# A change to a kernel

A Trainium2 kernel in raw Bass. Each change is traced through the code before it is run; then its result is given, and at the end why.

## The inputs

From the reference program:

~~~python
D_MODEL = 1024
BATCH = 1
SEQ = 1024
DEPTH = 1
GRID_W = 64
CTX_LEN = 256
HY_WIDTH = 512
HY_ORDER = 2
HY_COLS = (HY_ORDER + 1) * HY_WIDTH
S5_WIDTH = 512
S5_GROUP = 16
S5_GROUPS = S5_WIDTH // S5_GROUP
S5_STATE = 64
MIX_WIDTH = HY_WIDTH + S5_WIDTH
IN_COLS = HY_COLS + S5_WIDTH
SHORT_CONV = 3
POS_EMB_DIM = 33
FILTER_WIDTH = 64
FILTER_OUT = HY_ORDER * 2 * HY_WIDTH
DECAY_FAST = 0.3
DECAY_SLOW = 1.5
DECAY_TARGET = 1e-2
N_EXPERTS = 16
EXPERT_FF = 2816
CAPACITY_FACTOR = 2
N_MOD = 6
NORM_EPS = 1e-6
kernel_name = "hybrid_hyena_s5_ec_dit_block"
~~~

The reference program's inputs, by name, type and shape:

~~~text
x: float32 [1, 1024, 1024]
c: float32 [1, 1024]
ctx: float32 [1, 256, 1024]
c_ctx: float32 [1024]
mod_w: float32 [1, 1024, 6144]
mod_b: float32 [1, 6144]
norm1_g: float32 [1, 1024]
norm2_g: float32 [1, 1024]
w_in: float32 [1, 1024, 2048]
w_out: float32 [1, 1024, 1024]
conv_w: float32 [1, 3, 1536]
conv_b: float32 [1, 1536]
hy_w1: float32 [1, 33, 64]
hy_b1: float32 [1, 64]
hy_freq: float32 [1, 2, 64]
hy_w2: float32 [1, 64, 64]
hy_b2: float32 [1, 64]
hy_w3: float32 [1, 64, 2048]
hy_b3: float32 [1, 2048]
hy_bias: float32 [1, 2, 512]
s5_lam_re: float32 [1, 2, 32, 64]
s5_lam_im: float32 [1, 2, 32, 64]
s5_log_step: float32 [1, 2, 32]
s5_b_re: float32 [1, 2, 32, 64, 16]
s5_b_im: float32 [1, 2, 32, 64, 16]
s5_c_re: float32 [1, 2, 32, 16, 64]
s5_c_im: float32 [1, 2, 32, 16, 64]
s5_d: float32 [1, 512]
s5_glu_w: float32 [1, 512, 512]
s5_glu_b: float32 [1, 512]
router_w: float32 [1, 1024, 16]
ex_w_gate: float32 [1, 16, 1024, 2816]
ex_w_up: float32 [1, 16, 1024, 2816]
ex_w_down: float32 [1, 16, 2816, 1024]
final_g: float32 [1024]
~~~

## The kernel

This version passes the check below. Parts that the changes do not touch are left out, as marked.

~~~python
import math
from contextlib import ExitStack
import concourse.bass as bass
# ... lines 4 to 9 stand in the diff
ACT = mybir.ActivationFunctionType
AX = mybir.AxisListType
P = 128
D = 1024
SEQ = 1024
CTX = 256
TOK = CTX + SEQ
KD = D // P
GRID = 64
HY = 512
HQ = HY // P
S5W = 512
NG, NP, NH = 32, 64, 16
PAIRS = NG // 2
T = 8
CH = TOK // T
# ... lines 26 to 28 left out
NE, FF, CAP = 16, 2816, 128
HALF = SEQ // 2
FEATS, FW = 33, 64
# ... lines 32 to 34 left out
NEXP = 2 * (T + 1)
# ... lines 36 to 38 left out
def shape_constants():
# ... lines 40 to 42 left out
    def tiles(m):
# ... lines 44 to 62 left out
    out["decay"] = np.ascontiguousarray(np.exp(-np.outer(tt, deltas)).reshape(8, P, HY).transpose(1, 0, 2)).astype(np.float32)
    steps = np.concatenate([np.arange(T + 1), np.arange(T, -1, -1), np.arange(CH)])
    out["steps"] = np.tile(steps.astype(np.float32), (P, 1))
    out["identity"] = np.eye(P, dtype=np.float32)
    return out
class Links:
    def __init__(self, eng, sem):
        self.eng, self.sem, self.n = eng, sem, 0
    def __call__(self, ins):
        self.n += 1
        ins.then_inc(self.sem, 1)
        self.eng.wait_ge(self.sem, self.n)
def bcast(ap, shape):
    return ap.unsqueeze(len(shape) - 1).to_broadcast(shape)
# ... lines 77 to 82 stand in the diff
        kb = 256
        def at(first, n, start=0):
            return a[:, (start + first) * kb:(start + first) * kb + n * kb]
        self.at = at
# ... lines 87 to 90 left out
        self.h_t = at(48, 40).rearrange("p (k t) -> p k t", k=KD)
        self.spec = at(88, 32).rearrange("p (a f c) -> p a f c", a=4, f=4)
        self.ring = at(120, 32).rearrange("p (s n) -> p s n", s=4)
        self.tmp = at(152, 24)
        self.bc = at(176, 20).rearrange("p (b n) -> p b n", b=5)
        small = at(196, 8)
        self.cols = small[:, 0:NROWS]
        self.mod_cols = small[:, 80:112].rearrange("p (j w) -> p j w", w=2)
        self.ident = small[:, 128:256]
        self.ones = small[:, 256:384]
        self.rstd = small[:, 384:400]
        self.inv_col = small[:, 400:404]
        self.scale1 = small[:, 404:420].rearrange("p (w k) -> p w k", w=2)
        self.gate_t = small[:, 420:436]
        self.idx_t = small[:, 436:452].bitcast(I32)
        self.idx_now = small[:, 452:453].bitcast(U32)
        self.silu_c = small[:, 460:476]
        self.inv_row = small[:, 512:1024]
        self.small = small
        self.extra = small[:, 1024:2048]
        self.G1, self.A2, self.SH2, self.G2, self.FG = range(5)
# ... lines 112 to 119 stand in the diff
    def end_stage(self):
        if self.stage_sems:
            self.nc.clear_and_free_semaphores(self.stage_sems)
            self.nc.all_engine_barrier()
        self.stage_sems = []
def modulation(k):
    nc, ps = k.nc, k.ps
    rows = k.tmp[0:NROWS, 0:P]
    mod_rows = k.tmp[0:2, 128:128 + 2 * D]
    bias = k.tmp[:, 2304:2304 + 2 * 512].rearrange("p (b n) -> p b n", b=2)
    wbuf = k.at(120, 32).rearrange("p (s k n) -> p s k n", s=2, k=KD)
    wmod = k.i["mod_w"].rearrange("l (k p) n -> p (l k) n", p=P)
    norm2 = k.tmp[:, 3400:3400 + D]
    loaded, ready, turned, silu, wgot = k.sem("m_rows"), k.sem("m_const"), k.sem("m_turned"), k.sem("m_silu"), [k.sem(f"m_w{s}") for s in range(2)]
    bgot = [k.sem(f"m_b{s}") for s in range(2)]
    mm, ev, tr, rows_in, own, zeroed = k.sem("m_mm"), k.sem("m_ev"), k.sem("m_tr"), k.sem("m_bc"), k.sem("m_own"), k.sem("m_zero")
    NCH = 6 * D // 512
    with nc.Block() as block:
        @block.sync
        def _(sp):
            def rows_of(name, ap):
                r, n = ROWS[name]
                sp.dma_start(rows[r:r + n, :], ap).then_inc(loaded, 16)
# ... lines 143 to 149 left out
            sp.dma_start(k.ident, k.c["identity"]).then_inc(loaded, 16)
# ... lines 151 to 157 left out
        def _(pool):
            nc.gpsimd.memset(k.ones, 1.0).then_inc(ready, 1)
            nc.gpsimd.memset(k.spec, 0.0).then_inc(ready, 1)
            pool.dma_start(norm2, k.i["norm2_g"].to_broadcast([P, D])).then_inc(rows_in, 16)
            pool.dma_start(k.bc[:, k.FG, :], k.i["final_g"].rearrange("(a n) -> a n", a=1).to_broadcast([P, D])).then_inc(rows_in, 16)
# ... lines 163 to 166 left out
        def _(pe):
            pe.wait_ge(loaded, 128)
            nc.tensor.transpose(ps[:, 7, 0:NROWS], rows, k.ident[0:NROWS, 0:NROWS]).then_inc(turned, 1)
            pe.wait_ge(silu, 1)
# ... lines 171 to 187 left out
        def _(act):
            act.wait_ge(turned, 1)
            nc.scalar.activation(k.silu_c, ps[:, 7, 0:16], ACT.Silu).then_inc(silu, 1)
        @block.vector
        def _(dve):
            link = Links(dve, own)
            dve.wait_ge(turned, 1)
            dve.wait_ge(silu, 1)
            link(nc.vector.tensor_copy(k.cols, ps[:, 7, 0:NROWS]))
            for n in range(NCH):
# ... lines 198 to 202 left out
                else:
                    which, h = divmod(n - 4, 2)
# ... lines 205 to 214 left out
def projection(k):
    nc, ps = k.nc, k.ps
# ... lines 217 to 220 left out
    got, ss, own_v, own_s, norm, tr, ev, tdone = k.sem("p_x"), k.sem("p_ss"), k.sem("p_dve"), k.sem("p_act"), k.sem("p_norm"), k.sem("p_tr"), k.sem("p_ev"), k.sem("p_sqrt")
    got3 = [k.sem(f"p_x{s}") for s in range(3)]
    with nc.Block() as block:
        @block.sync
        def _(sp):
            for n in range(NT):
                if n >= 3:
                    sp.wait_ge(norm, n - 2)
                src = k.i["ctx"][0, n * P:(n + 1) * P, :] if n < 2 else k.i["x"][0, (n - 2) * P:(n - 1) * P, :]
# ... lines 230 to 277 left out
    with nc.Block() as block:
# ... lines 279 to 315 left out
        def _(dve):
# ... lines 317 to 324 left out
            for q in range(HQ):
# ... lines 326 to 333 left out
                nc.vector.tensor_copy(o[:, :, CCH:CH], z).then_inc(conv, 1)
    tr, ev = k.sem("v_tr"), k.sem("v_ev")
    with nc.Block() as block:
        @block.tensor
        def _(pe):
            for n in range(16):
                which, j = n % 2, n // 2
                if n >= 4:
                    pe.wait_ge(ev, n - 3)
                for q in range(HQ):
                    src = z_t[:, which * HQ + q, :].rearrange("p (t r) -> p r t", r=2)[:, j // 4, (j % 4) * P:(j % 4 + 1) * P]
# ... lines 345 to 347 left out
        def _(dve):
            for n in range(16):
                which, j = n % 2, n // 2
# ... lines 351 to 355 left out
def filters(k, order):
    nc, ps = k.nc, k.ps
    tag = f"f{order}_"
    sd = k.greg.rearrange("p (w j c) -> p w j c", w=2, j=8)
    w1 = k.tmp[0:FEATS, 0:FW]
    w2 = k.tmp[0:FW, 64:128]
    vec = k.tmp[0:FW, 128:136]
    feats = k.at(120, 4)[0:FEATS, :]
    w3 = k.at(124, 8)[0:FW, 0:2 * HY]
    b3 = k.at(128, 4)[0:1, :]
# ... lines 366 to 382 stand in the diff
            n = 0
            for ap, src in ((w1, k.i["hy_w1"][0]), (w2, k.i["hy_w2"][0]), (feats, k.c["feats_t"]),
                            (vec[:, 0:1], k.i["hy_b1"].rearrange("l n -> n l")), (vec[:, 1:2], k.i["hy_b2"].rearrange("l n -> n l")),
                            (vec[:, 2:3], k.i["hy_freq"][0, 0:1].rearrange("l n -> n l")), (vec[:, 3:4], k.i["hy_freq"][0, 1:2].rearrange("l n -> n l")),
                            (w3, k.i["hy_w3"][0, :, order * 2 * HY:(order + 1) * 2 * HY]), (b3, k.i["hy_b3"][:, order * 2 * HY:(order + 1) * 2 * HY]),
                            (decay, k.c["decay"]), (hyb, k.i["hy_bias"][0, order:order + 1, :])):
                sp.dma_start(ap, src).then_inc(loaded, 16)
            sp.wait_ge(loaded, 11 * 16)
        @block.tensor
        def _(pe):
            pe.wait_ge(loaded, 11 * 16)
            for layer in range(2):
                for h in range(2):
                    if layer:
                        pe.wait_ge(sine, 1)
                        nc.tensor.matmul(ps[0:FW, 2 + h, :], w2, hid[2][:, h * 512:(h + 1) * 512], start=True, stop=True).then_inc(mm, 1)
                    else:
                        nc.tensor.matmul(ps[0:FW, h, :], w1, feats[:, h * 512:(h + 1) * 512], start=True, stop=True).then_inc(mm, 1)
# ... lines 401 to 415 left out
        def _(pool):
            for j in range(8):
                pool.wait_ge(absd, j + 1)
                if j == 0:
                    nc.gpsimd.tensor_tensor(acc, ab[:, 0, 0, :], ab[:, 0, 1, :], ALU.add).then_inc(pss, 1)
                    pool.wait_ge(pss, 1)
                else:
                    for w in range(2):
                        nc.gpsimd.tensor_tensor(acc, acc, ab[:, j % 2, w, :], ALU.add).then_inc(pss, 1)
                        pool.wait_ge(pss, 2 * j + w)
        @block.scalar
        def _(act):
# ... lines 428 to 430 left out
            for j in range(8):
# ... lines 432 to 434 left out
                nc.scalar.activation(ab[:, j % 2], fb[:, 2 * (j % 2):2 * (j % 2) + 2, :], ACT.Abs).then_inc(absd, 1)
        @block.vector
        def _(dve):
            link = Links(dve, own)
            dve.wait_ge(loaded, 11 * 16)
            link(nc.vector.tensor_scalar(vec[:, 4:6], vec[:, 2:4], INV_TURN, None, ALU.mult))
            for layer in range(2):
# ... lines 442 to 445 left out
                nc.vector.tensor_tensor(hid[1], hid[0], hid[1], ALU.subtract).then_inc(hready, 1)
            for j in range(8):
# ... lines 448 to 458 left out
                nc.vector.tensor_tensor(d, bw, fw, ALU.subtract).then_inc(kf, 1)
# ... lines 460 to 466 left out
    ring = [k.sem(tag + f"ring{s}") for s in range(4)]
    mm2, cp, own2, done = k.sem(tag + "mm2"), k.sem(tag + "cp"), k.sem(tag + "own2"), k.sem(tag + "done")
    half = k.tmp[:, 0:4 * HY].rearrange("p (b w c) -> p b w c", b=2, w=2)
    with nc.Block() as block:
# ... lines 471 to 486 left out
        def _(act):
            for f in range(4):
# ... lines 489 to 492 left out
                nc.scalar.activation(half[:, f % 2, 1, :], ps[:, 4 * (f % 2) + 3, :], ACT.Copy).then_inc(cp, 1)
        @block.vector
        def _(dve):
            for f in range(4):
# ... lines 497 to 502 left out
                nc.vector.tensor_tensor(k.spec[:, 3, f, :], so, ps[:, b + 2, :], ALU.subtract).then_inc(done, 1)
def long_conv(k, order):
    nc, ps = k.nc, k.ps
    tag = f"l{order}_"
    g = k.greg.rearrange("p (a f c) -> p a f c", a=4, f=4)
    ring = [k.sem(tag + f"ring{s}") for s in range(4)]
    half = k.at(152, 8).rearrange("p (b w c) -> p b w c", b=2, w=2)
    u = k.at(160, 16).rearrange("p (w c) -> p w c", w=8)
    mm, cp, own, done, inv, fin = k.sem(tag + "mm"), k.sem(tag + "cp"), k.sem(tag + "own"), k.sem(tag + "done"), k.sem(tag + "inv"), k.sem(tag + "fin")
    with nc.Block() as block:
        @block.sync
        def _(sp):
            for f in range(4):
                sp.dma_start(k.ring[:, f, :], k.c["dft_signal"][f].rearrange("p m k n -> p (m k n)")).then_inc(ring[f], 16)
            for i in range(4):
                sp.wait_ge(mm, i + 1)
                sp.dma_start(k.ring[:, i, :], k.c["dft_inverse"][i].rearrange("p k n -> p (k n)")).then_inc(ring[i], 16)
        @block.tensor
        def _(pe):
            for f in range(4):
                pe.wait_ge(ring[f], 16)
# ... lines 524 to 531 left out
            for n in range(8):
                par, tile = divmod(n, 4)
                if n % 4 == 0:
                    pe.wait_ge(ring[2 * par], 32)
                    pe.wait_ge(ring[2 * par + 1], 32)
# ... lines 537 to 546 left out
        def _(act):
            for f in range(4):
# ... lines 549 to 551 left out
                nc.scalar.activation(half[:, f % 2, 0, :], ps[:, 4 * (f % 2) + 1, :], ACT.Copy)
                nc.scalar.activation(half[:, f % 2, 1, :], ps[:, 4 * (f % 2) + 3, :], ACT.Copy).then_inc(cp, 1)
        @block.vector
        def _(dve):
            link = Links(dve, own)
            tt = nc.vector.tensor_tensor
            for f in range(4):
                dve.wait_ge(cp, f + 1)
                b = 4 * (f % 2)
                co, so = half[:, f % 2, 0, :], half[:, f % 2, 1, :]
                re, um, reb, umb = (u[:, i, :] for i in range(4))
                tt(re, ps[:, b, :], co, ALU.add)
# ... lines 564 to 570 stand in the diff
                    tt(t0, a, kre, ALU.mult)
                    tt(t1, m, kim, ALU.mult)
                    tt(t2, m, kre, ALU.mult)
                    link(tt(t3, a, kim, ALU.mult))
                    tt(a, t0, t1, ALU.add)
                    link(tt(m, t2, t3, ALU.subtract))
                tt(g[:, 0, f, :], re, umb, ALU.add)
                tt(g[:, 1, f, :], um, reb, ALU.add)
                tt(g[:, 2, f, :], re, umb, ALU.subtract)
                tt(g[:, 3, f, :], um, reb, ALU.subtract).then_inc(done, 1)
# ... lines 581 to 586 left out
                else:
                    o = k.x2t[:, tile, :].rearrange("p (t r) -> p r t", r=2)[:, par, :]
                    nc.vector.scalar_tensor_tensor(o, ps[:, n % 4, :], k.inv_col[:, tile:tile + 1], o, ALU.mult, ALU.mult).then_inc(fin, 1)
# ... lines 590 to 603 stand in the diff
    bre = k.at(48, 10).rearrange("p (c j) -> p c j", j=CH)
    bim = k.at(58, 10).rearrange("p (c j) -> p c j", j=CH)
    t1 = k.at(68, 10).rearrange("p (c j) -> p c j", j=CH)
    t2 = k.at(78, 10).rearrange("p (c j) -> p c j", j=CH)
# ... lines 608 to 611 left out
    uc = k.at(128, 10).rearrange("p (g j) -> p g j", j=CH)
    ys = k.at(138, 8).rearrange("p (g j) -> p g j", j=XCH)
    lw = k.at(146, 8)[0:32, 0:8 * 240].rearrange("p (a n) -> p a n", a=8)
    tmp = k.at(154, 22)
    pre = tmp[:, 0:576].rearrange("p (c e) -> p c e", e=NEXP)
# ... lines 617 to 635 stand in the diff
    cneg = par[:, 512:1024].rearrange("p (c h) -> p c h", c=NC)
    sc = [k.at(58 + 3 * i, 3)[:, 0:576].rearrange("p (c e) -> p c e", e=NEXP) for i in range(3)]
    sb = [k.at(70 + 2 * i, 2).rearrange("p (c h) -> p c h", c=NC) for i in range(2)]
    loaded, turned, own, aready, adone, pz, spread, bdz = (k.sem("s_" + n) for n in ("load", "turned", "own", "aready", "adone", "pz", "spread", "bdz"))
    with nc.Block() as block:
        @block.sync
        def _(sp):
            sp.dma_start(rows[0:32, :], k.i["s5_lam_re"].rearrange("l d (a w) p -> (l d a) (w p)", w=2)).then_inc(loaded, 16)
            sp.dma_start(rows[32:64, :], k.i["s5_lam_im"].rearrange("l d (a w) p -> (l d a) (w p)", w=2)).then_inc(loaded, 16)
            sp.dma_start(rows[64:96, 0:2], k.i["s5_log_step"].rearrange("l d (a w) -> (l d a) w", w=2)).then_inc(loaded, 16)
            sp.dma_start(step, k.c["steps"]).then_inc(loaded, 16)
            for r, name in enumerate(("s5_b_re", "s5_b_im")):
                for d in range(2):
                    sp.dma_start(braw[:, r, d * PAIRS:(d + 1) * PAIRS, :], k.i[name][0, d].rearrange("(a w) p h -> (w p) a h", w=2)).then_inc(loaded, 16)
            for r, name in enumerate(("s5_c_re", "s5_c_im")):
                for d in range(2):
                    for q in range(2):
                        for a in range(8):
                            src = k.i[name][0, d, 16 * q + 2 * a:16 * q + 2 * a + 2].rearrange("w h p -> h w p")
                            sp.dma_start(craw[16 * a:16 * a + 16, r, d, q, :].rearrange("h (w p) -> h w p", w=2), src).then_inc(loaded, 16)
# ... lines 656 to 660 left out
        def _(pe):
            pe.wait_ge(loaded, NL)
            pe.wait_ge(spread, 1)
            nc.tensor.transpose(ps[:, 0, 0:96], rows, k.ident[0:96, 0:96]).then_inc(turned, 1)
# ... lines 665 to 680 left out
        def _(dve):
            link = Links(dve, own)
            tt, ts = nc.vector.tensor_tensor, nc.vector.tensor_scalar
            dve.wait_ge(loaded, NL)
# ... lines 685 to 694 left out
            tt(sc[0], bcast(xr, [P, NC, NEXP]), e, ALU.mult).then_inc(aready, 1)
# ... lines 696 to 736 left out
def s5_half(k, hh, b):
    nc, ps = k.nc, k.ps
    cos, sin, dec, bre, bim, t1, t2, ep, et, ot, ll, uc, ys, lw = (b[n] for n in "cos sin dec bre bim t1 t2 ep et ot ll uc ys lw".split())
    pre, pim, bd, ct, cneg, bbar, step, tau8, r8 = (b[n] for n in "pre pim bd ct cneg bbar step tau8 r8".split())
    tag = f"h{hh}_"
    S = lambda n: k.sem(tag + n)
# ... lines 743 to 763 left out
    with nc.Block() as block:
        @block.sync
        def _(sp):
            src = k.z_u.rearrange("(g h) s j -> s h g j", h=NH)
            for s in range(T):
                sp.dma_start(uc[NH * s:NH * s + NH, :, :], src[s, :, 16 * hh:16 * hh + 16, :]).then_inc(ugot, 16)
# ... lines 770 to 774 left out
            sp.wait_ge(ugot, 128)
        @block.vector
# ... lines 777 to 784 stand in the diff
                r, d, a = i // 4, (i // 2) % 2, 4 * (i % 2)
                nc.vector.tensor_copy(et[:, r, d, a:a + 4, :], ps[:, i % 4, :].rearrange("p (a n) -> p a n", a=4)).then_inc(ev, 1)
# ... lines 787 to 819 left out
    with nc.Block() as block:
# ... lines 821 to 851 left out
        def _(act):
# ... lines 853 to 856 left out
            for c in range(16):
                act.wait_ge(smm, c + 1)
                nc.scalar.activation(bre[:, c, :], ps[:, c % 4, 0:CH], ACT.Copy)
                nc.scalar.activation(bim[:, c, :], ps[:, c % 4, CH:2 * CH], ACT.Copy).then_inc(sev, 1)
            for n in range(4):
                act.wait_ge(omm, n + 1)
                h4, w = divmod(n, 2)
                nc.scalar.activation(ys.rearrange("p (a w) j -> p w a j", w=2)[:, w, 4 * h4:4 * h4 + 4, :], ps[:, 4 + n, :].rearrange("p (g j) -> p g j", g=4), ACT.Copy).then_inc(oev, 1)
# ... lines 865 to 896 left out
        def _(sp):
            sp.wait_ge(oev, 4)
            dst = k.z_y.rearrange("(g h) t j -> t h g j", h=NH)
# ... lines 900 to 902 left out
def glu_and_out(k):
    nc, ps = k.nc, k.ps
# ... lines 905 to 908 left out
    sg = k.at(72, 8).rearrange("p (s n) -> p s n", s=4)
    wo = k.at(80, 32).rearrange("p (k n) -> p k n", k=KD)
    x2 = k.x2v
    loaded, pre, gel, mm, sig, fin, got, omm, own, xg, wgot = (k.sem("g_" + n) for n in ("load", "pre", "gelu", "mm", "sig", "fin", "got", "omm", "own", "x", "w"))
    with nc.Block() as block:
        @block.sync
        def _(sp):
            sp.dma_start(yl, k.z_y.rearrange("(q p) t j -> p q (t j)", p=P)).then_inc(loaded, 16)
            for q in range(4):
                sp.dma_start(ul[:, q, :].rearrange("p (t j) -> p t j", t=T), k.z_u[q * P:(q + 1) * P, :, CCH:CH]).then_inc(loaded, 16)
            sp.dma_start(gw, k.i["s5_glu_w"].rearrange("l (q p) n -> p (l q) n", p=P)).then_inc(wgot, 16)
            sp.dma_start(wo, k.i["w_out"].rearrange("l (q p) n -> p (l q) n", p=P)).then_inc(wgot, 16)
            sp.dma_start(x2, k.i["x"].rearrange("b (m p) n -> p (b m) n", p=P)).then_inc(xg, 16)
        @block.vector
        def _(dve):
            link = Links(dve, own)
            dve.wait_ge(loaded, 80)
# ... lines 926 to 928 left out
            for n in range(8):
# ... lines 930 to 933 left out
                nc.vector.tensor_tensor(o, sg[:, n % 4, :].rearrange("p (t j) -> p t j", t=4), a, ALU.mult).then_inc(fin, 1)
            dve.wait_ge(xg, 16)
            for n in range(16):
# ... lines 937 to 939 left out
                if n >= 4:
                    dve.wait_ge(got, n - 3)
# ... lines 942 to 944 left out
                nc.vector.tensor_tensor(x2[:, m, h * 512:(h + 1) * 512], x2[:, m, h * 512:(h + 1) * 512], t, ALU.add).then_inc(got, 1)
                dve.wait_ge(got, n + 1)
        @block.scalar
        def _(act):
# ... lines 949 to 952 left out
            for n in range(8):
# ... lines 954 to 957 left out
                nc.scalar.activation(sg[:, n % 4, :], ps[:, n % 4, :], ACT.Sigmoid, bias=k.cols[:, r + q:r + q + 1]).then_inc(sig, 1)
        @block.tensor
        def _(pe):
# ... lines 961 to 970 left out
            for n in range(16):
                m, h = divmod(n, 2)
                if n >= 4:
                    pe.wait_ge(got, n - 3)
                for kk in range(8):
                    src = (k.x2t if kk < 4 else y5)[:, kk % 4, m * P:(m + 1) * P]
                    last = nc.tensor.matmul(ps[:, 4 + n % 4, :], src, wo[:, kk, h * 512:(h + 1) * 512], start=kk == 0, stop=kk == 7)
                last.then_inc(omm, 1)
def route(k):
    nc, ps = k.nc, k.ps
    x2 = k.x2v
    h2 = k.at(0, 12).rearrange("p (s n) -> p s n", s=3)
    h2t = k.at(12, 8).rearrange("p (s n) -> p s n", s=2)
    sq = k.at(20, 4)
    rw = k.at(24, 1)[:, 0:128].rearrange("p (k e) -> p k e", k=KD)
    lg = k.at(25, 1)[:, 0:128].rearrange("p (m e) -> p m e", m=8)
    red = k.at(26, 1)[:, 0:32]
    aff = k.at(48, 4)[0:NE, :]
    vals = k.at(52, 1)[0:NE, 0:CAP]
    idx = k.at(53, 1)[0:NE, 0:CAP].bitcast(U32)
# ... lines 991 to 1005 stand in the diff
                if m:
                    act.wait_ge(ss, m)
                nc.scalar.activation(sq, x2[:, m, :], ACT.Square, accum_out=k.rstd[:, m:m + 1]).then_inc(ss, 1)
            act.wait_ge(mean, 1)
            nc.scalar.activation(k.rstd[:, 0:8], k.rstd[:, 0:8], ACT.Sqrt).then_inc(rt, 1)
            for m in range(8):
# ... lines 1012 to 1014 left out
                nc.scalar.activation(h2t[:, m % 2, :], ps[:, 2 * (m % 2):2 * (m % 2) + 2, :].rearrange("p b n -> p (b n)"), ACT.Copy).then_inc(tev, 1)
# ... lines 1016 to 1023 left out
        def _(pe):
            pe.wait_ge(loaded, 16)
# ... lines 1026 to 1038 left out
            last.then_inc(atr, 1)
            pe.wait_ge(ex, 3)
            nc.tensor.transpose(ps[:, 4, 0:NE], vals, k.ident[0:NE, 0:NE])
            nc.tensor.transpose(ps[:, 4, NE:2 * NE], idf, k.ident[0:NE, 0:NE]).then_inc(ftr, 1)
        @block.vector
        def _(dve):
# ... lines 1045 to 1047 left out
            nc.vector.tensor_scalar(r, r, 1.0 / D, EPS, ALU.mult, ALU.add).then_inc(mean, 1)
            dve.wait_ge(rt, 1)
            link(nc.vector.reciprocal(r, r))
            for m in range(8):
                if m >= 3:
                    dve.wait_ge(put[m % 3], 16 * (m // 3))
# ... lines 1054 to 1061 left out
            nc.vector.tensor_tensor(lg, z, bcast(mx, [P, 8, NE]), ALU.subtract).then_inc(ex, 1)
# ... lines 1063 to 1065 left out
            nc.vector.tensor_tensor(lg, lg, bcast(sm, [P, 8, NE]), ALU.mult).then_inc(ex, 1)
            dve.wait_ge(atr, 1)
            link(nc.vector.tensor_copy(aff, ps[0:NE, 5:7, :].rearrange("p b n -> p (b n)")))
            for i in range(CAP // 8):
                s = slice(8 * i, 8 * i + 8)
                link(nc.vector.max(vals[:, s], aff))
                nc.vector.max_index(idx[:, s], vals[:, s], aff)
                link(nc.vector.match_replace(aff, vals[:, s], aff, -1.0))
            nc.vector.tensor_copy(idf, idx).then_inc(ex, 1)
            dve.wait_ge(ftr, 1)
            nc.vector.tensor_copy(k.gate_t, ps[:, 4, 0:NE])
            link(nc.vector.tensor_copy(k.idx_t, ps[:, 4, NE:2 * NE]))
def experts(k):
    nc, ps = k.nc, k.ps
    W = 512
# ... lines 1081 to 1205 stand in the diff
    m_ = k.at(0, 32).rearrange("p (m n) -> p m n", m=8)
    sq = k.at(32, 4)
    loaded, add, ss, mean, rt, put, own = (k.sem("z_" + n) for n in ("load", "add", "ss", "mean", "sqrt", "put", "own"))
    outd = k.sem("z_out")
# ... lines 1210 to 1215 stand in the diff
                sp.dma_start(k.out[0, m * P:(m + 1) * P, :], m_[:, m, :]).then_inc(outd, 16)
            sp.wait_ge(outd, 128)
        @block.scalar
        def _(act):
            for m in range(8):
# ... lines 1221 to 1223 left out
                nc.scalar.activation(sq, x2[:, m, :], ACT.Square, accum_out=k.rstd[:, m:m + 1]).then_inc(ss, 1)
            act.wait_ge(mean, 1)
            nc.scalar.activation(k.rstd[:, 0:8], k.rstd[:, 0:8], ACT.Sqrt).then_inc(rt, 1)
# ... lines 1227 to 1233 stand in the diff
            dve.wait_ge(ss, 8)
            dve.wait_ge(add, 8)
            r = k.rstd[:, 0:8]
            nc.vector.tensor_scalar(r, r, 1.0 / D, EPS, ALU.mult, ALU.add).then_inc(mean, 1)
            dve.wait_ge(rt, 1)
            link(nc.vector.reciprocal(r, r))
            for m in range(8):
                nc.vector.scalar_tensor_tensor(m_[:, m, :], x2[:, m, :], k.rstd[:, m:m + 1], k.bc[:, k.FG, :], ALU.mult, ALU.mult).then_inc(put, 1)
# ... lines 1242 to 1272 left out
~~~

## The check

Each version is built for the chip and then run in the instruction-level simulator with its race detector on. The run must end, and the outputs must be finite and agree with the reference within bounds. A version can fail by a data race, a semaphore race, a deadlock, NaN or inf, wrong values, a read of memory that it has not written, or a refusal by the build. The simulator fills memory that was never written with NaN and refuses most reads of bytes that still belong to an earlier tile. The race detector takes semaphore waits and drains, with what follows from them, as order. Queue order serves between TensorE's matmuls and transposes, except in the row-tile case below; on another engine it does not order a compute instruction's write after an earlier compute instruction's read, whatever the distance. It also counts as data races, when nothing orders them, two engines on one PSUM bank and 32-partition quadrant, reads included; two matmuls from different row tiles of one tiling mode into one bank and quadrant; and two Pool instructions in which different Q7 cores both read or both write the same 16 partitions, the cores being counted from each operand's start partition. A wait on an engine's compute instruction covers its earlier compute instructions. Most reads of SBUF or PSUM bytes last written under another tensor's name are refused, padding included.

## Change 1, to the kernel above

~~~diff
--- before.py
+++ after.py
@@ -4,6 +4,7 @@
 import numpy as np
 from concourse import mybir
 F32 = mybir.dt.float32
+F32R = mybir.dt.float32r
 I32 = mybir.dt.int32
 U32 = mybir.dt.uint32
 ALU = mybir.AluOpType
@@ -77,6 +78,7 @@
 class Core:
     def __init__(self, nc, ctx, ins, consts, out):
         self.nc, self.ctx, self.i, self.c, self.out = nc, ctx, ins, consts, out
+        self.base = -(-nc.sbuf_base // 32) * 32
         self.arena = ctx.enter_context(nc.sbuf_tensor("arena", [P, 52224], F32))
         self.ps = ctx.enter_context(nc.psum_tensor("psum", [P, 8, 512], F32))
         a = self.arena
@@ -112,8 +114,11 @@
         self.z_u = nc.dram_tensor("scratch_u", (S5W, T, CH), F32).ap()
         self.z_y = nc.dram_tensor("scratch_y", (S5W, T, XCH), F32).ap()
         self.h2 = nc.dram_tensor("scratch_h2", (SEQ, D), F32).ap()
+        self.x2d = nc.dram_tensor("scratch_x2", (SEQ, D), F32).ap()
         self.moe = nc.dram_tensor("scratch_moe", (SEQ, D), F32).ap()
         self.stage_sems = []
+    def over(self, name, first, n, dtype=F32R):
+        return self.nc.alloc_sbuf_tensor_at(name, [P, n * 256], dtype, offset=self.base + first * 1024)[:, :]
     def sem(self, name):
         self.stage_sems.append(self.nc.alloc_semaphore(name=name))
         return self.stage_sems[-1]
@@ -366,17 +371,12 @@
     decay = k.at(132, 16).rearrange("p (j c) -> p j c", j=8)
     hid = [k.tmp[0:FW, 256 + i * SEQ:256 + (i + 1) * SEQ] for i in range(3)]
     fb = k.tmp[:, 3584:3584 + 4 * HY].rearrange("p (w c) -> p w c", w=4)
-    acc = k.at(170, 2)
-    hyb = k.at(172, 2)[0:1, :]
-    acc = k.tmp[:, 4608 + 1024:4608 + 1024 + HY]
-    fb = k.tmp[:, 3584:3584 + 4 * HY].rearrange("p (w c) -> p w c", w=4)
     hyb = k.extra[0:1, 0:HY]
     ab = k.at(64, 8).rearrange("p (b w c) -> p b w c", b=2, w=2)
     absd = k.sem(tag + "abs")
     acc = k.extra[:, HY:2 * HY]
     loaded, mm, sv, own, kf, pss, sine = k.sem(tag + "load"), k.sem(tag + "mm"), k.sem(tag + "scale"), k.sem(tag + "own"), k.sem(tag + "k"), k.sem(tag + "norm"), k.sem(tag + "sine")
     hready = k.sem(tag + "h")
-    wts = {"hy_w1": w1, "hy_w2": w2}
     with nc.Block() as block:
         @block.sync
         def _(sp):
@@ -564,7 +564,6 @@
                 tt(umb, ps[:, b, :], co, ALU.subtract)
                 tt(um, ps[:, b + 2, :], so, ALU.add)
                 link(tt(reb, ps[:, b + 2, :], so, ALU.subtract))
-                y = []
                 for bar, (a, m) in enumerate(((re, um), (reb, umb))):
                     kre, kim = k.spec[:, 2 * bar, f, :], k.spec[:, 2 * bar + 1, f, :]
                     t0, t1, t2, t3 = (u[:, 4 + i, :] for i in range(4))
@@ -590,14 +589,6 @@
 def s5(k):
     nc, ps = k.nc, k.ps
     NC = 2 * PAIRS
-    pos = [0]
-    def take(kb_, *dims):
-        first = pos[0]
-        pos[0] += kb_
-        assert pos[0] <= 32 or first >= 48, pos
-        if first < 32 and pos[0] == 32:
-            pos[0] = 48
-        return k.at(first, kb_)
     cos = k.at(0, 10).rearrange("p (c j) -> p c j", j=CH)
     sin = k.at(10, 10).rearrange("p (c j) -> p c j", j=CH)
     dec = k.at(20, 10).rearrange("p (c j) -> p c j", j=CH)
@@ -617,19 +608,12 @@
     pim = tmp[:, 576:1152].rearrange("p (c e) -> p c e", e=NEXP)
     bd = tmp[:, 1152:1152 + 2048].rearrange("p (r c w h) -> p r c w h", r=2, c=NC, w=2)
     ct = tmp[:, 3200:3200 + 1024].rearrange("p (r c h) -> p r c h", r=2, c=NC)
-    cn = tmp[:, 4224:4224 + 512].rearrange("p (c h) -> p c h", c=NC)
-    bb = tmp[:, 4736:4736 + 512 + 384]
     par = k.extra
     rows = k.at(48, 1)[0:96, 0:P]
     braw = k.at(50, 4).rearrange("p (r c h) -> p r c h", r=2, c=NC)
     craw = k.at(54, 4).rearrange("p (r d q n) -> p r d q n", r=2, d=2, q=2)
-    bbar = k.at(28, 4).rearrange("p (r c h) -> p r c h", r=2, c=NC)
-    step = k.at(26, 1)[:, 0:NEXP + CH]
     step = k.at(30, 2)[:, 0:NEXP + CH]
     bbar = k.at(154 + 18, 4).rearrange("p (r c h) -> p r c h", r=2, c=NC)
-    assert 4736 <= 18 * 256 + 1024
-    cn = tmp[:, 3200 + 1024:3200 + 1024 + 384]
-    cn = k.at(86, 2)[:, 0:512].rearrange("p (c h) -> p c h", c=NC) if False else None
     lt = par[:, 0:96]
     dt, xr, tau = par[:, 96:128], par[:, 128:160], par[:, 160:192]
     tau8, r8, mm_, q0, q1, w0_, w1_ = (par[:, 192 + 32 * i:224 + 32 * i] for i in range(7))
@@ -777,8 +761,6 @@
         def _(dve):
             link = Links(dve, own)
             table(nc.vector.tensor_tensor, link, ep, bbar[:, 0], bbar[:, 1], (T + 2, 0), 1, t3, t4)
-            nc.vector.tensor_copy(k.small[:, 476:477], k.small[:, 480:481]) if False else None
-            n = link.n
             nc.vector.tensor_copy(t3[:, 0:1], t4[:, 0:1]).then_inc(epd, 1)
             for i in range(8):
                 dve.wait_ge(tr, i + 1)
@@ -991,15 +973,18 @@
     idf = k.at(54, 1)[0:NE, 0:CAP]
     loaded, ss, mean, rt, hh, own, tr, tev, lmm, ex, atr, own3, ftr, exd = (k.sem("r_" + n) for n in ("load", "ss", "mean", "sqrt", "h2", "own", "tr", "tev", "lmm", "exp", "atr", "own3", "ftr", "exd"))
     put = [k.sem(f"r_put{s}") for s in range(3)]
+    spilled = k.sem("r_spilled")
     with nc.Block() as block:
         @block.sync
         def _(sp):
+            sp.dma_start(k.x2d.rearrange("(m p) n -> p m n", p=P), x2).then_inc(spilled, 16)
             sp.dma_start(rw, k.i["router_w"].rearrange("l (k p) e -> p (l k) e", p=P)).then_inc(loaded, 16)
             for m in range(8):
                 sp.wait_ge(hh, m + 1)
                 sp.dma_start(k.h2[m * P:(m + 1) * P, :], h2[:, m % 3, :]).then_inc(put[m % 3], 16)
             for s in range(3):
                 sp.wait_ge(put[s], 16 * len(range(s, 8, 3)))
+            sp.wait_ge(spilled, 16)
         @block.scalar
         def _(act):
             for m in range(8):
@@ -1081,125 +1066,199 @@
     widths = [(f, min(W, FF - f)) for f in range(0, FF, W)]
     NCW = len(widths)
     FT = FF // P
-    NS = 6
-    LOADS = 3 * NCW
-    assert LOADS % NS == 0
-    ring = k.at(0, 16 * NS).rearrange("p (s n) -> p s n", s=NS)
-    pos = 16 * NS
-    xe = k.at(pos, 4)
-    xt = k.at(pos + 4, 4).rearrange("p (k t) -> p k t", k=KD)
-    act_ = k.at(pos + 8, 11)
-    actt = k.at(pos + 19, 11).rearrange("p (f t) -> p f t", t=P)
-    ye = k.at(pos + 30, 4)
-    sg = k.at(pos + 34, 4).rearrange("p (s n) -> p s n", s=2)
-    got = [k.sem(f"e_ring{s}") for s in range(NS)]
-    free = [k.sem(f"e_free{s}") for s in range(NS)]
-    spared, idxr, gat, xtr, xev, silu, amul, atr, aev, yev, put = (k.sem("e_" + n) for n in ("spared", "idx", "gather", "xtr", "xev", "silu", "amul", "atr", "aev", "yev", "put"))
-    USES = LOADS // NS
-    def used(e, n):
-        return e * USES + n // NS + 2
-    NTR = -(-FT // 4)
+    NS, NHI = 6, 3
+    UNITS = 3 * NCW
+    DOWN = 2 * NCW
+    assert UNITS % NS == 0 and UNITS % NHI == 0
+    XT_AT = DOWN + 3
+    tiles = [min(4, FT - 4 * c) for c in range(NCW)]
+    def elements(n):
+        return KD * widths[n // 2][1] if n < DOWN else tiles[n - DOWN] * D
+    raw = [k.over(f"w_raw{s}", 16 * s, 16, F32) for s in range(NS)]
+    low = [k.over(f"w_low{s}", 16 * s, 16) for s in range(NS)]
+    high = [k.over(f"w_high{s}", 16 * (NS + s), 16) for s in range(NHI)]
+    xe = k.at(144, 4)
+    xt_h, xt_l = k.over("x_high", 148, 4), k.over("x_low", 152, 4)
+    at_h, at_l = k.over("a_high", 156, 11), k.over("a_low", 167, 11)
+    xt_f, at_f = xt_h.bitcast(F32), at_h.bitcast(F32)
+    act_ = k.at(178, 4).rearrange("p (s n) -> p s n", s=2)
+    sg = k.at(182, 4).rearrange("p (s n) -> p s n", s=2)
+    ye = k.extra
+    idx_next = k.small[:, 453:454].bitcast(U32)
+    spare = k.small[0:1, 480:481]
+    zero = k.small[:, 481:482].bitcast(I32)
+    got = [k.sem(f"e_got{s}") for s in range(NS)]
+    used, hi_done, lo_done, idxr, gat, xtr, xev, silu, amul, atr, ahi, alo, yev, put, spared = (
+        k.sem("e_" + n) for n in ("used", "high", "low", "idx", "gather", "xtr", "xev", "silu", "amul", "atr", "ahi", "alo", "yev", "put", "spared"))
+    xhi = k.sem("e_xhi")
     wg = k.i["ex_w_gate"].rearrange("l e (k p) f -> l e p k f", p=P)
     wu = k.i["ex_w_up"].rearrange("l e (k p) f -> l e p k f", p=P)
     wd = k.i["ex_w_down"].rearrange("l e (f p) n -> l e p f n", p=P)
+    def experts_of(eng, body):
+        with eng.Fori(0, NE - 1) as e:
+            body(e, False)
+        body(NE - 1, True)
+    def multiplied(e, n):
+        return e * UNITS + n + 1 + NS
+    def which(e):
+        return bass.ds(e, 1)
     with nc.Block() as block:
         @block.sync
         def _(sp):
-            with sp.Fori(0, NE) as e:
-                for n in range(LOADS):
+            def loads(e, last):
+                for n in range(UNITS):
                     s = n % NS
-                    sp.wait_ge(free[s], e * USES + n // NS + 1)
-                    if n < 2 * NCW:
+                    sp.wait_ge(used, e * UNITS + n + 1)
+                    if n < DOWN:
                         f0, w = widths[n // 2]
-                        src = (wg, wu)[n % 2][0, bass.ds(e, 1), :, :, f0:f0 + w].rearrange("e p k f -> p (e k) f")
-                        dst = ring[:, s, 0:KD * w].rearrange("p (k f) -> p k f", k=KD)
+                        src = (wg, wu)[n % 2][0, which(e), :, :, f0:f0 + w].rearrange("e p k f -> p (e k) f")
+                        dst = raw[s][:, 0:KD * w].rearrange("p (k f) -> p k f", k=KD)
                     else:
-                        c = n - 2 * NCW
-                        t = min(4, FT - 4 * c)
-                        src = wd[0, bass.ds(e, 1), :, 4 * c:4 * c + t, :].rearrange("e p f n -> p (e f) n")
-                        dst = ring[:, s, 0:t * D].rearrange("p (f n) -> p f n", f=t)
+                        c = n - DOWN
+                        src = wd[0, which(e), :, 4 * c:4 * c + tiles[c], :].rearrange("e p f n -> p (e f) n")
+                        dst = raw[s][:, 0:tiles[c] * D].rearrange("p (f n) -> p f n", f=tiles[c])
                     sp.dma_start(dst, src).then_inc(got[s], 16)
+            experts_of(sp, loads)
         @block.gpsimd
         def _(pool):
-            spare = k.small[0:1, 480:481]
             nc.gpsimd.memset(spare, 0.0).then_inc(spared, 1)
-            pool.wait_ge(spared, 1)
-            with pool.Fori(0, NE) as e:
-                nc.gpsimd.tensor_copy(k.idx_now, k.idx_t[:, bass.ds(e, 1)].bitcast(U32)).then_inc(idxr, 1)
-                pool.wait_ge(idxr, e + 1)
-                pool.wait_ge(spared, 2 * e + 1)
-                nc.gpsimd.tensor_tensor(spare, spare, spare, ALU.add).then_inc(spared, 1)
-                pool.indirect_dma_start(xe, None, k.h2, bass.IndirectOffsetOnAxis(ap=k.idx_now, axis=0)).then_inc(gat, 16)
-                pool.wait_ge(gat, e * 16 + 16)
-                pool.wait_ge(yev, e + 1)
-                pool.wait_ge(spared, 2 * e + 2)
-                nc.gpsimd.tensor_tensor(spare, spare, spare, ALU.add).then_inc(spared, 1)
+            nc.gpsimd.memset(zero, 0).then_inc(spared, 1)
+            pool.wait_ge(spared, 2)
+            nc.gpsimd.tensor_tensor(k.idx_now.bitcast(I32), k.idx_t[:, 0:1], zero, ALU.add).then_inc(idxr, 1)
+            pool.wait_ge(idxr, 1)
+            pool.indirect_dma_start(xe, None, k.h2, bass.IndirectOffsetOnAxis(ap=k.idx_now, axis=0)).then_inc(gat, 16)
+            def tokens(e, last):
+                if not last:
+                    nc.gpsimd.tensor_tensor(idx_next.bitcast(I32), k.idx_t[:, bass.ds(e + 1, 1)], zero, ALU.add).then_inc(idxr, 1)
+                    pool.wait_ge(idxr, 2 * e + 2)
+                    pool.wait_ge(xtr, e + 1)
+                    pool.wait_ge(spared, 2 * e + 2)
+                    nc.gpsimd.tensor_tensor(spare, spare, spare, ALU.add).then_inc(spared, 1)
+                    pool.indirect_dma_start(xe, None, k.h2, bass.IndirectOffsetOnAxis(ap=idx_next, axis=0)).then_inc(gat, 16)
+                    pool.wait_ge(gat, e * 16 + 32)
+                pool.wait_ge(yev, e + 2)
+                if not last:
+                    pool.wait_ge(spared, 2 * e + 3)
+                    nc.gpsimd.tensor_tensor(spare, spare, spare, ALU.add).then_inc(spared, 1)
                 pool.indirect_dma_start(k.moe, bass.IndirectOffsetOnAxis(ap=k.idx_now, axis=0), ye, None, compute_op=ALU.add).then_inc(put, 16)
                 pool.wait_ge(put, e * 16 + 16)
+                if not last:
+                    nc.gpsimd.tensor_tensor(k.idx_now.bitcast(I32), idx_next.bitcast(I32), zero, ALU.add).then_inc(idxr, 1)
+                    pool.wait_ge(idxr, 2 * e + 3)
+            experts_of(pool, tokens)
         @block.tensor
         def _(pe):
-            for s in range(NS):
-                pe.sem_inc(free[s], 1)
-            with pe.Fori(0, NE) as e:
-                pe.wait_ge(gat, e * 16 + 16)
+            def transpose_tokens(gathered):
+                pe.wait_ge(gat, gathered)
                 for kk in range(KD):
                     last = nc.tensor.transpose(ps[:, 4 + kk // 4, (kk % 4) * P:(kk % 4 + 1) * P], xe[:, kk * P:(kk + 1) * P], k.ident)
                 last.then_inc(xtr, 1)
+            def transpose_act(e, c):
+                pe.wait_ge(amul, e * NCW + c + 1)
+                for i in range(tiles[c]):
+                    last = nc.tensor.transpose(ps[:, 4 + c % 2, i * P:(i + 1) * P], act_[:, c % 2, i * P:(i + 1) * P], k.ident)
+                last.then_inc(atr, 1)
+            def products(e, last_e):
                 pe.wait_ge(xev, e + 1)
-                for c, (f0, w) in enumerate(widths):
-                    if c >= 2:
-                        pe.wait_ge(amul, e * NCW + c - 1)
-                    for g in range(2):
-                        n = 2 * c + g
-                        s = n % NS
-                        pe.wait_ge(got[s], e * (16 * USES) + 16 * (n // NS + 1))
-                        m = ring[:, s, 0:KD * w].rearrange("p (k f) -> p k f", k=KD)
+                for n in range(UNITS):
+                    pe.wait_ge(lo_done, e * UNITS + n + 1)
+                    h, l = high[n % NHI], low[n % NS]
+                    if n < DOWN:
+                        c, w = n // 2, widths[n // 2][1]
+                        if c >= 2 and n % 2 == 0:
+                            pe.wait_ge(amul, e * NCW + c - 1)
                         for kk in range(KD):
-                            last = nc.tensor.matmul(ps[:, 2 * (c % 2) + g, 0:w], xt[:, kk, :], m[:, kk, :], start=kk == 0, stop=kk == KD - 1)
-                        last.then_inc(free[s], 1)
-                for b in range(NTR):
-                    t = min(4, FT - 4 * b)
-                    pe.wait_ge(amul, e * NCW + min(b + 1, NCW))
-                    if b >= 2:
-                        pe.wait_ge(aev, e * NTR + b - 1)
-                    for i in range(t):
-                        f = 4 * b + i
-                        last = nc.tensor.transpose(ps[:, 4 + b % 2, i * P:(i + 1) * P], act_[:, f * P:(f + 1) * P], k.ident)
-                    last.then_inc(atr, 1)
-                pe.wait_ge(yev, e)
-                for c in range(NCW):
-                    t = min(4, FT - 4 * c)
-                    n = 2 * NCW + c
-                    s = n % NS
-                    pe.wait_ge(got[s], e * (16 * USES) + 16 * (n // NS + 1))
-                    pe.wait_ge(aev, e * NTR + c + 1)
-                    for h in range(2):
-                        for i in range(t):
+                            x = slice(kk * P, (kk + 1) * P)
+                            f = slice(kk * w, (kk + 1) * w)
+                            o = ps[:, 2 * (c % 2) + n % 2, 0:w]
+                            nc.tensor.matmul(o, xt_h[:, x], h[:, f], start=kk == 0, stop=False)
+                            nc.tensor.matmul(o, xt_h[:, x], l[:, f], start=False, stop=False)
+                            last = nc.tensor.matmul(o, xt_l[:, x], h[:, f], start=False, stop=kk == KD - 1)
+                    else:
+                        c = n - DOWN
+                        pe.wait_ge(alo, e * NCW + c + 1)
+                        if c == 0:
+                            pe.wait_ge(yev, e + 1)
+                        for i in range(tiles[c]):
                             f = 4 * c + i
-                            last = nc.tensor.matmul(ps[:, 6 + h, :], actt[:, f, :], ring[:, s, i * D + h * 512:i * D + (h + 1) * 512], start=f == 0, stop=f == FT - 1)
-                    last.then_inc(free[s], 1)
+                            a = slice(f * P, (f + 1) * P)
+                            for x, m, first in ((at_h, h, True), (at_h, l, False), (at_l, h, False)):
+                                for half in range(2):
+                                    last = nc.tensor.matmul(ps[:, 6 + half, :], x[:, a], m[:, i * D + half * 512:i * D + (half + 1) * 512],
+                                                            start=f == 0 and first, stop=f == FT - 1 and x is at_l)
+                    last.then_inc(used, 1)
+                    if n % 2 == 0 and 2 <= n <= DOWN:
+                        transpose_act(e, n // 2 - 1)
+                    if n == XT_AT and not last_e:
+                        transpose_tokens(e * 16 + 32)
+            pe.sem_inc(used, NS)
+            transpose_tokens(16)
+            experts_of(pe, products)
         @block.scalar
         def _(act):
-            with act.Fori(0, NE) as e:
+            def high_part(e, n):
+                act.wait_ge(got[n % NS], e * (16 * UNITS // NS) + 16 * (n // NS + 1))
+                act.wait_ge(used, multiplied(e, n - NHI))
+                w = elements(n)
+                nc.scalar.activation(high[n % NHI][:, 0:w], raw[n % NS][:, 0:w], ACT.Copy).then_inc(hi_done, 1)
+            def high_tokens(e):
                 act.wait_ge(xtr, e + 1)
-                nc.scalar.activation(xt.rearrange("p k t -> p (k t)"), ps[:, 4:6, :].rearrange("p b n -> p (b n)"), ACT.Copy).then_inc(xev, 1)
-                for c, (f0, w) in enumerate(widths):
-                    act.wait_ge(free[2 * c % NS], used(e, 2 * c))
-                    nc.scalar.activation(sg[:, c % 2, 0:w], ps[:, 2 * (c % 2), 0:w], ACT.Silu).then_inc(silu, 1)
-                for b in range(NTR):
-                    t = min(4, FT - 4 * b)
-                    act.wait_ge(atr, e * NTR + b + 1)
-                    nc.scalar.activation(actt[:, 4 * b:4 * b + t, :].rearrange("p f t -> p (f t)"), ps[:, 4 + b % 2, 0:t * P], ACT.Copy).then_inc(aev, 1)
+                nc.scalar.activation(xt_h, ps[:, 4:6, :].rearrange("p b n -> p (b n)"), ACT.Copy).then_inc(xhi, 1)
+            def step(e, last_e):
+                for n in range(UNITS):
+                    if n % 2 == 0 and 2 <= n <= DOWN:
+                        c = n // 2 - 1
+                        w = widths[c][1]
+                        act.wait_ge(used, multiplied(e, n - 1))
+                        nc.scalar.activation(sg[:, c % 2, 0:w], ps[:, 2 * (c % 2), 0:w], ACT.Silu).then_inc(silu, 1)
+                    if n % 2 == 1 and 3 <= n <= DOWN + 1:
+                        c = (n - 3) // 2
+                        act.wait_ge(atr, e * NCW + c + 1)
+                        nc.scalar.activation(at_h[:, 4 * c * P:(4 * c + tiles[c]) * P], ps[:, 4 + c % 2, 0:tiles[c] * P], ACT.Copy).then_inc(ahi, 1)
+                    if n == XT_AT + 1 and not last_e:
+                        high_tokens(e + 1)
+                    if n + 2 < UNITS:
+                        high_part(e, n + 2)
+                    elif not last_e:
+                        high_part(e + 1, n + 2 - UNITS)
+            high_tokens(0)
+            high_part(0, 0)
+            high_part(0, 1)
+            experts_of(act, step)
         @block.vector
         def _(dve):
-            with dve.Fori(0, NE) as e:
-                for c, (f0, w) in enumerate(widths):
-                    dve.wait_ge(silu, e * NCW + c + 1)
-                    dve.wait_ge(free[(2 * c + 1) % NS], used(e, 2 * c + 1))
-                    nc.vector.tensor_tensor(act_[:, f0:f0 + w], sg[:, c % 2, 0:w], ps[:, 2 * (c % 2) + 1, 0:w], ALU.mult).then_inc(amul, 1)
-                dve.wait_ge(free[(LOADS - 1) % NS], used(e, LOADS - 1))
-                dve.wait_ge(put, e * 16)
-                nc.vector.tensor_scalar(ye, ps[:, 6:8, :].rearrange("p b n -> p (b n)"), k.gate_t[:, bass.ds(e, 1)], None, ALU.mult).then_inc(yev, 1)
+            def low_part(e, n):
+                dve.wait_ge(hi_done, e * UNITS + n + 1)
+                w = elements(n)
+                nc.vector.tensor_tensor(low[n % NS][:, 0:w], raw[n % NS][:, 0:w], high[n % NHI][:, 0:w].bitcast(F32), ALU.subtract).then_inc(lo_done, 1)
+            def low_tokens(e):
+                dve.wait_ge(xhi, e + 1)
+                nc.vector.tensor_tensor(xt_l, ps[:, 4:6, :].rearrange("p b n -> p (b n)"), xt_f, ALU.subtract).then_inc(xev, 1)
+            def step(e, last_e):
+                for n in range(UNITS):
+                    if n % 2 == 0 and 2 <= n <= DOWN:
+                        c = n // 2 - 1
+                        w = widths[c][1]
+                        dve.wait_ge(silu, e * NCW + c + 1)
+                        nc.vector.tensor_tensor(act_[:, c % 2, 0:w], sg[:, c % 2, 0:w], ps[:, 2 * (c % 2) + 1, 0:w], ALU.mult).then_inc(amul, 1)
+                    if n % 2 == 1 and 3 <= n <= DOWN + 1:
+                        c = (n - 3) // 2
+                        a = slice(4 * c * P, (4 * c + tiles[c]) * P)
+                        dve.wait_ge(ahi, e * NCW + c + 1)
+                        nc.vector.tensor_tensor(at_l[:, a], ps[:, 4 + c % 2, 0:tiles[c] * P], at_f[:, a], ALU.subtract).then_inc(alo, 1)
+                    if n == XT_AT + 1 and not last_e:
+                        low_tokens(e + 1)
+                    if n + 1 < UNITS:
+                        low_part(e, n + 1)
+                    elif not last_e:
+                        low_part(e + 1, 0)
+                dve.wait_ge(used, multiplied(e, UNITS - 1))
+                dve.wait_ge(idxr, 2 * e + 1)
+                nc.vector.tensor_scalar(ye, ps[:, 6:8, :].rearrange("p b n -> p (b n)"), k.gate_t[:, which(e)], None, ALU.mult).then_inc(yev, 1)
+            dve.sem_inc(yev, 1)
+            low_tokens(0)
+            low_part(0, 0)
+            experts_of(dve, step)
 def finish(k):
     nc = k.nc
     x2 = k.x2v
@@ -1210,6 +1269,7 @@
     with nc.Block() as block:
         @block.sync
         def _(sp):
+            sp.dma_start(x2, k.x2d.rearrange("(m p) n -> p m n", p=P)).then_inc(loaded, 16)
             sp.dma_start(m_, k.moe.rearrange("(m p) n -> p m n", p=P)).then_inc(loaded, 16)
             for m in range(8):
                 sp.wait_ge(put, m + 1)
@@ -1227,7 +1287,7 @@
         @block.vector
         def _(dve):
             link = Links(dve, own)
-            dve.wait_ge(loaded, 16)
+            dve.wait_ge(loaded, 32)
             for m in range(8):
                 link(nc.vector.tensor_tensor(m_[:, m, :], m_[:, m, :], k.bc[:, k.G2, :], ALU.mult))
                 nc.vector.tensor_tensor(x2[:, m, :], x2[:, m, :], m_[:, m, :], ALU.add).then_inc(add, 1)
~~~

### Trace

**Step 1, the hunks in order.**
- Header: adds `F32R`.
- `Core`: adds `self.base`, the DRAM scratch `x2d` and `over()`, which lays named tensors over arena bytes.
- `filters`, `long_conv`, `s5`, `s5_half`: drop doubled assignments, `wts`, `y`, `take`, `cn`, `bb`, two asserts and `n`.
- `route`: SP stores x2 to `x2d` on `spilled`, with a final wait.
- `experts`: rewritten. It has 6 raw/low slots, 3 high slots, split f32r operands, semaphores `used`, `hi_done`, `lo_done`, `xhi`, `ahi`, `alo`, and a peeled last expert.
- `finish`: reloads x2; the wait becomes 32.

**Step 2, removed lines.** Does a later line need one? In `filters` the last `acc` is `k.extra[:, HY:2 * HY]`, the last `hyb` is `k.extra[0:1, 0:HY]`, and the first `fb` is identical to the deleted one. `step` and `bbar` keep their last values. `y` is not read in the printed loop, and `cn` was None. Outside `experts` and `finish`, no removed line emits an instruction or a wait. Some s5 lines are left out, so an unseen use of `bb` cannot be excluded.

**Step 3, space.** Raw/low 0-96 KiB, high 96-144, xe 144-148, xt_h 148-152, xt_l 152-156, at_h 156-167, at_l 167-178, act_ 178-182, sg 182-186. `bc` spans 176-196: G2 is 188-192 and FG 192-196, so `finish` keeps both. G1, A2 and SH2 are overwritten after the stages that use them. `ye` is `extra`, the last 4 KiB of `small`. Columns 453, 480 and 481 of `small` lie outside idx_t (436-451) and silu_c (460-475). The location of x2v is left out, but `finish` rewrites all of it by DMA under the arena's name.

**Step 4, names.** Is any byte read under a different name from its last write? DMA writes `w_raw`; ACT reads raw, and DVE reads raw while writing `w_low` in place. PE reads `w_low`. The next DMA restores `w_raw`. `xt_f`, `at_f` and the high bitcast remain views of their own tensors. Sizes agree: 8*512=4096, 8*256=2048, 4*1024=4096, and 2*1024=2048 for the last unit. `xe`, `act_`, `sg` and `ye` are arena views throughout. In `finish`, `m_` and `x2` are DMA-written as arena before reading. The overlays require the arena to begin at `base`; all their accesses are consistent among themselves, and 186 KiB is below the constants in use.

**Step 5, slots.** NCW=6, FT=22, UNITS=18, DOWN=12, XT_AT=15, tiles 4,4,4,4,4,2. With N=18e+n, SP waits `used >= N+1`. PE starts it at 6, so N=0..5 pass, and N=6 needs 7, meaning unit 0 is done. ACT waits `got` at 48e+16(n//6+1) and `used >= N+4`, meaning unit N-3 is done, which is the last user of high[N%3]. Unit 17 of expert 15 has N=287: SP needs 288, or 282 products. DVE waits `hi_done >= N+1`, PE waits `lo_done >= N+1`. A slot's next DMA follows PE's use, which follows both other readers.

**Step 6, banks 0-3.** Unit 2c writes bank 2(c%2), unit 2c+1 the one after. ACT's Silu waits for unit 2c+1, and DVE waits for silu. PE's `transpose_act(e, c)` after unit 2c+2 waits `amul`. Chunk 2 reuses banks 0 and 1 after amul 6e+1, and the next expert's chunks follow amul 6e+6. Meanwhile unit 2c+2 writes the other pair. `sg` and `act_` alternate: Silu c needs unit 2c+1, by which PE has waited amul c-1 and done transpose c-2. TensorE matmuls complete in program order, as the Trainium skill's TensorE page states, so `used` covers the transposes too.

**Step 7, banks 4-5.** Could transpose c overwrite a bank that ACT or DVE still reads for c-2? DVE reads chunk c-2 at step 2c-1, then does low_part(2c). PE waited that lo_done before unit 2c, and transpose c comes after unit 2c+2. DVE waited `ahi`, so ACT's read is covered as well. For tokens after unit 15, PE has waited low_part(15), made in step 14, after chunk 5's read in step 13. The token reads are ACT then DVE by `xhi`, and PE waits `xev` before the next expert. No two engines meet in one bank.

**Step 8, banks 6-7 and ye.** Unit 12 waits `yev >= e+1`; the initial sem_inc serves e=0, later values the previous evacuation. Start is set only at f=0 in the high-high product, once per half and bank; stop is at f=21 with at_l. DVE waits `used >= 18e+24`, all 18 units. Its `idxr >= 2e+1` comes from the idx_now write after put e-1, so ye is free. At e=15 it needs 31, and iteration 14 gives 2*14+3=31.

**Step 9, Pool.** idxr is 1 at first; iteration e adds idx_next (2e+2) and idx_now (2e+3). The gather waits `xtr >= e+1`, so xe has been read. idx_next is rewritten only after gat and idxr waits, idx_now after put. `spared` starts at 2, waits 2e+2 and 2e+3, and ends at 2e+4, the next trip's value. The adds are all int32 with operands in SBUF; the skill's GPSIMD page makes this add exact. The last scatter waits yev 17=1+16. Both memsets are written before use by the wait for 2.

**Step 10, can the cross-engine order lock?** Around c=0: PE unit 2 needs low 2 (DVE step 1) and high 2 (ACT step 0). Then transpose 0 needs DVE step 2, which needs Silu in ACT step 2, which needs unit 1. ACT step 3 needs atr 1, which is now available. Unit 3 needs high 3 from ACT step 1 and low 3 from DVE step 2. At the end, unit 15, gather e+1, transpose, ACT step 16, DVE step 16 with low 17, then unit 17. Gather e+1 needs only xtr e+1 and earlier puts. DVE's yev for e needs put e-1, whose trigger was yev e+1. The chain always moves forward. For e=15 the token work is skipped on all engines alike.

**Step 11, remaining buffers.** xt_h is rewritten after xtr e+2, behind units 0-11. at_h chunk 0 is rewritten at the next atr, behind unit 12. DVE's reads of xt_h and at_h precede xev and alo, which PE has waited on.

**Step 12, operands and values.** Both matmul operands are F32R, written as F32R by ACT or DVE. Each DVE subtraction from PSUM has one PSUM input. High plus low with three products drops only the low-low term, so values should stay close. The build's handling of f32r and overlaid allocation is not stated by the Trainium skill.

**Step 13, spill.** SP waits `spilled >= 16` before route ends. `finish` waits 32 for both loads on DVE; ACT's first wait there is left out, though `add` is the evident link.

**Step 14, weighing.** No fault follows from the printed lines. The riskiest access is DVE's in-place `low` over `raw`, which `hi_done` closes against ACT and `lo_done` and `used` against PE and SP. The forecast is a pass, with remaining doubt in the f32r rules and overlay placement.

Verdict before the run: it passes the check (chance of passing: 82 in 100).

### Result

The version passed the check.

## Why change 1 passed

A near version was refused by the build:

~~~text
AssertionError: SBUF tensor w_low_4769 offset=16481 not aligned to 32
  line 1310, in build: s()
  line 1308, in <lambda>: lambda: long_conv(k, 1), lambda: s5(k), lambda: glu_and_out(k), lambda: route(k), lambda: experts(k), lambda: finish(k)]
  line 1079, in experts: low = k.rounded("w_low", 0, 16 * NS).rearrange("p (s n) -> p s n", s=NS)
  line 121, in rounded: t = self.nc.alloc_sbuf_tensor_at(name, [P, n * 256], F32R, offset=self.base + first * 1024)
~~~

From that version to this one (the hunks that bear on the fault; 9 others are left out):

~~~diff
--- before.py
+++ after.py
@@ -79,5 +79,5 @@
     def __init__(self, nc, ctx, ins, consts, out):
         self.nc, self.ctx, self.i, self.c, self.out = nc, ctx, ins, consts, out
-        self.base = nc.sbuf_base
+        self.base = -(-nc.sbuf_base // 32) * 32
         self.arena = ctx.enter_context(nc.sbuf_tensor("arena", [P, 52224], F32))
         self.ps = ctx.enter_context(nc.psum_tensor("psum", [P, 8, 512], F32))
~~~

The change places F32 and F32R tensors over arena bytes at an explicit offset, `offset=self.base + first * 1024`. It could most easily have broken at the base. The line that keeps it right is `self.base = -(-nc.sbuf_base // 32) * 32`.

The near version had `self.base = nc.sbuf_base`, and its build stopped at `w_low`, whose `first` is 0. The message's offset=16481 is therefore the base itself. Since 515 * 32 = 16480, it is 1 byte past a multiple of 32. Every `first * 1024` is a multiple of 32, so that byte would remain in each overlay. Rounding up gives 16512, provided the base read is the same in this version. The deciding rule, a 32-byte aligned offset, comes from the message.

The near version stopped before any instruction ran, so its other differences were not run. No run isolates them.

The handshakes hold by count. `used` starts at `NS`. `sp.wait_ge(used, e * UNITS + n + 1)` frees a slot six units back, and `multiplied(e, n - NHI)` frees a high slot three units back. `hi_done` orders the in-place low write after ACT's read, and `lo_done` orders PE after both parts.

On a chip. No chip run of this version is shown, and a pass in the simulator leaves that open.

The trace in hindsight. Steps 5 to 11 decided it: slots, banks, token flow and cross-engine order recount correctly. Step 9 is false at "The adds are all int32": the three additions that write `k.idx_now` or `idx_next` are int32, but both `spare` additions use an F32 view set by `memset(spare, 0.0)`. The outcome does not hang on it.

Step 4 said the overlays need the arena at `base` but never tested the 32-byte alignment that stopped the near version. Step 12 left F32R rules and overlay allocation open; the pass settles them for the build and simulator, and shows the values inside the bounds. Steps 2, 3 and 13 rested partly on left-out lines: a use of `bb`, the place of `x2v`, and ACT's first wait in `finish`.

To carry over. When a change allocates tensors at explicit SBUF offsets over an existing arena, compute the base's remainder modulo the allocator's alignment, and check that the rounded base still matches the arena's start.
